# A change to a kernel

A Trainium2 kernel in raw Bass. Each change is traced through the code before it is run; then its result is given, and at the end why.

## The inputs

From the reference program:

~~~python
D_MODEL = 1024
BATCH = 1
SEQ = 1024
DEPTH = 1
CHUNK = 64
D_MIX = D_MODEL
HEAD_DIM = 64
N_HEADS_A = 8
N_HEADS_B = 8
D_A = N_HEADS_A * HEAD_DIM
D_B = N_HEADS_B * HEAD_DIM
SG_BLOCK = 128
Q_BLOCK = 128
D_FF = 2816
CONV_W = 3
EPS = 1e-6
D_IN = 2 * D_A + 3 * D_B + N_HEADS_B
DEPTH_2 = 2
GRID_W = 64
CTX_LEN = 256
A_HEADS = D_MODEL // (2 * HEAD_DIM)
A_WIDTH = A_HEADS * 2 * HEAD_DIM
A_IN_WIDTH = 4 * A_WIDTH
B_HEADS = D_MODEL // HEAD_DIM
B_KV_HEADS = 4
B_GROUP = B_HEADS // B_KV_HEADS
B_WIDTH = B_HEADS * HEAD_DIM
B_KV_WIDTH = B_KV_HEADS * HEAD_DIM
B_IN_WIDTH = 2 * B_WIDTH + 2 * B_KV_WIDTH
MIX_WIDTH = A_WIDTH
WINDOW = 128
BAND = Q_BLOCK + 2 * WINDOW
ROPE_THETA = 10000.0
NORM_EPS = 1e-6
SUBLN_EPS = 1e-5
NEG_INF = -1e30
ATTN_SCALE = HEAD_DIM ** -0.5
N_A_LAYERS = (DEPTH_2 + 1) // 2
N_B_LAYERS = DEPTH_2 // 2
_drawn_inputs = setup_inputs
def setup_inputs(seed=0):
    out = dict(first_inputs(seed))
    for name, value in second_inputs(seed + 1).items():
        if name != "x":
            out[name + "_2"] = value
    return out
def setup_inputs(seed=0):
    import zlib
    import numpy as np
    out = dict(_drawn_inputs(seed))
    spreads = {}
    factors = {'norm_mix_g': 3.295,
     'sg_ln_g': 7.86,
     'norm_ffn_g': 4.504,
     'b_conv': 4.303,
     'norm_final_g': 2.705,
     'b_mod_2': 4.468,
     'norm_g_2': 5.507,
     'a_lambda_q1_2': 7.545,
     'a_lambda_k1_2': 8.0,
     'a_subln_g_2': 7.719,
     'b_sink_2': 8.0,
     'final_g_2': 2.742}
    for name, (base, spread) in spreads.items():
        noise = np.random.default_rng([zlib.crc32(name.encode()), seed]).standard_normal(out[name].shape)
        drawn = base * np.exp(spread * noise) if base else spread * noise
        out[name] = __import__('jax').numpy.asarray(drawn.astype(out[name].dtype))
    for name, factor in factors.items():
        out[name] = (out[name] * factor).astype(out[name].dtype)
    return out
~~~

## The kernel

This version passes the check below. Parts that the changes do not touch are left out, as marked.

~~~python
from contextlib import ExitStack
import concourse.bass as bass
from concourse import mybir
F32 = mybir.dt.float32
F32R = mybir.dt.float32r
ALU = mybir.AluOpType
ACT = mybir.ActivationFunctionType
AX = mybir.AxisListType.X
P = 128
D = 1024
KT = D // P
CTX = 256
SEQ = 1024
TOK = CTX + SEQ
BANK = 512
DH = 64
D_FF = 2816
FT = D_FF // P
# ... lines 19 to 24 stand in the diff
V_MIX, V_FFN, V_FIN, V_G2, V_FG2, V_BMOD, V_SUB, V_LNG, V_C, V_END = 0, 8, 16, 24, 40, 48, 96, 97, 101, 117
X_COLS = slice(CTX, TOK)
DA_HEADS = 8
# ... lines 28 to 49 left out
    last = isinstance(h, int) and h == DA_HEADS
# ... lines 51 to 60 left out
):
# ... lines 62 to 65 left out
    with ExitStack() as ctx:
        def alloc(scope, name, shape, dt=F32):
            return scope.enter_context(nc.sbuf_tensor(name, shape, dt))
        def sb(name, shape, dt=F32):
            return alloc(ctx, name, shape, dt)
# ... lines 71 to 74 left out
        res = sb("res", [P, KT, TOK])
        hh = sb("hh", [P, KT, TOK], F32R)
        hl = sb("hl", [P, KT, TOK], F32R)
        w_raw = sb("w_raw", [P, 2, KT * P])
        wh = sb("wh", [P, 2, KT * P], F32R)
        wl = sb("wl", [P, 2, KT * P], F32R)
        ident = sb("ident", [P, P])
        ones = sb("ones", [P, P])
        swap = sb("swap", [P, P])
        masks = sb("masks", [P, 3, P], F32R)
        ones_r = sb("ones_r", [2, P], F32R)
        vec = sb("vec", [P, V_END])
        vec32 = sb("vec32", [P, V_BMOD])
        convv = sb("convv", [P, 4 * 2 * FT])
        mod = sb("mod", [P, 48, 2])
        modg = sb("modg", [P, 2, 2, KT])
        zero = sb("zero", [P, 1])
# ... lines 92 to 97 stand in the diff
        fb = sb("fb", [8, 1])
        s_wt = sb("s_wt", [P, 2, P])
        ps = ctx.enter_context(nc.psum_tensor("ps", [P, 8 * BANK], F32))
        def bank(b, n=1):
            return ps[:, b * BANK:(b + n) * BANK]
        acc = [bank(0, 3), bank(3, 3)]
        scope = ExitStack()
# ... lines 105 to 112 stand in the diff
        scope.close()
        scope = ExitStack()
        n_sq = alloc(scope, "n_sq", [P, 2, SEQ])
# ... lines 116 to 119 left out
        tok_out = alloc(scope, "tok_out", [P, 2, KT, P])
        scope.close()
        scope = ExitStack()
        z_out = alloc(scope, "z_out", [P, 2, TOK])
        f_x = alloc(scope, "f_x", [8, SEQ])
        f_a = alloc(scope, "f_a", [8, SEQ])
        inner = ExitStack()
# ... lines 127 to 132 stand in the diff
        s_u = alloc(scope, "s_u", [P, SEQ])
        s_v = alloc(scope, "s_v", [P, SEQ])
        s_w = alloc(scope, "s_w", [P, 2, P])
# ... lines 136 to 141 left out
        scope = ExitStack()
# ... lines 143 to 146 left out
        a_v = alloc(scope, "a_v", [P, QB, P])
# ... lines 148 to 154 left out
        scope = ExitStack()
# ... lines 156 to 164 left out
        scope = ExitStack()
# ... lines 166 to 182 left out
        scope = ExitStack()
        b_q = alloc(scope, "b_q", [P, 2, SEQ])
# ... lines 185 to 197 left out
        scope = ExitStack()
# ... lines 199 to 207 left out
        vec32_ready, cond_ready = sem("vec32_ready"), sem("cond_ready")
        tok_in, tok_turned, tok_kept = sem2("tok_in"), sem2("tok_turned"), sem2("tok_kept")
        lam_step = sem("lam_step")
        lam_exp = sem("lam_exp")
        mod_in, mod_summed, mod_kept = sem2("mod_in"), sem2("mod_summed"), sem2("mod_kept")
        modg_ready = sem("modg_ready")
# ... lines 214 to 227 left out
        r_swapped, r_read, r_turned, r_roped = sem("r_swapped"), sem("r_read"), sem("r_turned"), sem("r_roped")
        masks_ready = sem("masks_ready")
# ... lines 230 to 243 left out
        for name, w_uses, a_uses, z_uses in (
            ("gelu", (4, 4), (4, 4), (4, 4)), ("plain", (6, 6), (6, 6), (6, 6)), ("forget", (1, 0), (1, 0), (0, 0)),
            ("w_out", (4, 4), (4, 4), (0, 0)),
            ("ffn", (2 * CHUNKS, 2 * CHUNKS), (6 * CHUNKS, 6 * CHUNKS), (0, 0)),
            ("a_qk", (8, 8), (8, 8), (8, 8)), ("a_v", (4, 4), (4, 4), (4, 4)), ("a_gate", (4, 4), (4, 4), (4, 4)), ("a_out", (4, 4), (4, 4), (0, 0)),
            ("b_q", (4, 4), (4, 4), (4, 4)), ("b_k", (1, 1), (1, 1), (1, 1)), ("b_v", (1, 1), (1, 1), (1, 1)), ("b_gate", (4, 4), (4, 4), (4, 4)),
# ... lines 250 to 256 left out
        R0 = {"a_qk": 0, "b_q": 16, "b_k": 24}
        NORMS = {name: n for n, name in enumerate(("mix", "ffn", "fin", "a_x", "a_ctx", "b_x", "b_ctx", "out"))}
        SPLITS = {name: n for n, name in enumerate(("mix", "ffn", "a_x", "a_ctx", "b_x", "b_ctx"))}
# ... lines 260 to 272 stand in the diff
                for s in range(2):
                    sp.wait_ge(free[s], count)
                for dst, src in loads:
                    sp.dma_start(dst[:], src).then_inc(consts_in, 16)
            if tiles > 2:
                with sp.Fori(1, tiles // 2) as i:
                    tile_pair(i)
        @block.sync
        def _(sp):
            for dst, src in ((ident[:], const_ident), (swap[:], const_swap),
                             (maskrows[:, 0], const_causal), (maskrows[:, 1], const_before),
                             (lamrows[:, 0], a_lambda_q1_2.broadcast_to([P, DH])),
                             (lamrows[:, 1], a_lambda_k1_2.broadcast_to([P, DH])),
                             (lamrows[:, 2], a_lambda_q2_2.broadcast_to([P, DH])),
                             (lamrows[:, 3], a_lambda_k2_2.broadcast_to([P, DH])),
                             (sinks[:], b_sink_2.broadcast_to([P, 16])),
                             (fb[:], f_bias.rearrange("o h -> h o"))):
                sp.dma_start(dst, src).then_inc(consts_in, 16)
            for at, v in ((V_MIX, norm_mix_g), (V_FFN, norm_ffn_g), (V_G2, norm_g_2), (V_BMOD, b_mod_2),
# ... lines 292 to 294 left out
            for at, v in ((V_FIN, norm_final_g), (V_FG2, final_g_2), (V_C + KT, c_ctx_2)):
                sp.dma_start(rows[at:at + KT, :], v.rearrange("(t p) -> t p", p=P)).then_inc(rows_in, 16)
# ... lines 297 to 302 left out
            for s in range(2):
                sp.dma_start(tokrows[:, s], ctx_2[0, s * P:(s + 1) * P, :]).then_inc(tok_in[s], 16)
            with sp.Fori(0, QB // 2) as i:
# ... lines 306 to 318 stand in the diff
                sp.dma_start(w_raw[:, 0].rearrange("p (k n) -> p k n", k=KT)[:, :, 0:8],
                             w_in[0].rearrange("(k p) n -> p k n", p=P)[:, :, 20 * P:20 * P + 8]).then_inc(w_landed[0], 16)
            for s in range(2):
                sp.wait_ge(stored[s], 16 * (Z0["plain"][s] + 6) + 16)
            with sp.Fori(0, 4) as j:
# ... lines 324 to 327 left out
                for e in range(2):
                    sp.dma_start(s_b[e * DH:(e + 1) * DH, :],
                                 sg_b[0, bass.ds(2 * j + e, 1), :].broadcast_to([DH, P])).then_inc(s_in, 16)
# ... lines 331 to 339 left out
            weight_tiles(sp, "w_out", w_out[0], 0, 8)
            up = w_up[0].rearrange("(k p) n -> p k n", p=P)
            def up_tiles(chunk, e):
                for s in range(2):
                    sp.wait_ge(w_split[s], 2 * chunk + (W0["ffn"][s] + e) + 1)
                    sp.dma_start(w_raw[:, s].rearrange("p (k n) -> p k n", k=KT),
# ... lines 346 to 354 left out
                up_tiles(c, 1)
                down_rows(c)
                up_tiles(c + 1, 0)
# ... lines 358 to 364 stand in the diff
            with sp.Fori(0, DA_HEADS) as h:
                sp.wait_ge(da_scored1, 10 * h + 1)
                sp.dma_start(d_q[:], za[bass.ds(h * P, P), :]).then_inc(da.loaded, 16)
# ... lines 368 to 373 left out
            weight_tiles(sp, "a_out", w_o_2[0], 0, 8)
            weight_tiles(sp, "b_q", b_w_in_2[0], 0, 8, ((n_low, 4 * (SPLITS["b_ctx"] + 1) + 1), (r_cos, const_cos), (r_sin, const_sin)))
            weight_tiles(sp, "b_k", b_w_in_2[0], 8 * P, 2)
            weight_tiles(sp, "b_v", b_w_in_2[0], 10 * P, 2)
            weight_tiles(sp, "b_gate", b_w_in_2[0], 12 * P, 8)
            for s in range(2):
                sp.wait_ge(stored[s], 16 * (Z0["b_gate"][s] + 4) + 16)
            with sp.Fori(0, 4) as h:
                sp.wait_ge(ba.scored, 32 * h + 1)
                sp.dma_start(b_q[:], zb[bass.ds(h * 2 * P, 2 * P), X_COLS].rearrange("(t p) n -> p t n", p=P)).then_inc(ba.loaded, 16)
# ... lines 384 to 388 left out
                sp.dma_start(b_g[:], zb[bass.ds(h * 2 * P + 12 * P, 2 * P), X_COLS].rearrange("(t p) n -> p t n", p=P)).then_inc(ba_gloaded, 16)
# ... lines 390 to 395 left out
            for s in range(2):
                sp.wait_ge(out_stored[s], 16 * (KT // 2) + 16)
        def split(pool, base, use, s):
            pool.wait_ge(w_landed[s], 16 * use + 16 * (base[s] + 1))
            pool.wait_ge(w_used[s], use + base[s] + 1)
            pool.tensor_tensor(wh[:, s], w_raw[:, s], zero[:].broadcast_to([P, KT * P]), ALU.add).then_inc(w_high[s], 1)
# ... lines 402 to 415 left out
        def _(pool):
# ... lines 417 to 432 left out
            split_tiles(pool, "gelu", 8)
            split_tiles(pool, "plain", 12)
            split(pool, W0["forget"], 0, 0)
            with pool.Fori(0, 4) as j:
                pool.wait_ge(s_gated, 4 * j + 4)
                pool.tensor_tensor(hl[:, bass.ds(j, 1), X_COLS], s_y[:].unsqueeze(1),
                                   hh[:, bass.ds(j, 1), X_COLS].bitcast(F32), ALU.subtract).then_inc(s_low, 1)
# ... lines 440 to 444 left out
            def split_down(chunk):
                for s in range(2):
                    pool.wait_ge(d_landed[s], 16 * chunk + 16)
                    pool.wait_ge(d_used, chunk + 1)
                    pool.tensor_tensor(d_hi[:, s], d_raw[:, s], zero[:].broadcast_to([P, D]), ALU.add).then_inc(d_high[s], 1)
# ... lines 450 to 468 left out
            split_tiles(pool, "a_v", 8)
            split_tiles(pool, "a_gate", 8)
            with pool.Fori(0, DA_HEADS) as h:
                pool.wait_ge(da_gated, h + 1)
                pool.tensor_tensor(hl[:, bass.ds(h, 1)], d_g.unsqueeze(1), hh[:, bass.ds(h, 1)].bitcast(F32), ALU.subtract).then_inc(da.low, 1)
            split_tiles(pool, "a_out", 8)
            norm_rests(pool, "b_x", X_COLS)
            norm_rests(pool, "b_ctx", slice(0, CTX))
            split_tiles(pool, "b_q", 8)
# ... lines 478 to 491 left out
        def project_tile(pe, name, i, s, segs):
            pe.wait_ge(w_split[s], i + (W0[name][s] + 1) + 1)
            pe.wait_ge(acc_free[s], i + A0[name][s] + 1)
            for k in range(KT):
                wk = slice(k * P, (k + 1) * P)
                for c0, w, p0 in segs:
# ... lines 498 to 507 stand in the diff
                pe.wait_ge(r_read, 2 * i + (R0[name] + s) + 1)
                first = segs[-1][2] + segs[-1][1] - SEQ
# ... lines 510 to 512 left out
            project_tile(pe, name, 0, 0, segs)
            project_tile(pe, name, 0, 1, segs)
            swap_tile(0, 0)
            if tiles > 2:
                with pe.Fori(1, tiles // 2) as i:
                    project_tile(pe, name, i, 0, segs)
                    swap_tile(i - 1, 1)
                    project_tile(pe, name, i, 1, segs)
                    swap_tile(i, 0)
            swap_tile(tiles // 2 - 1, 1)
# ... lines 523 to 535 left out
        def _(pe):
            pe.wait_ge(consts_in, 16 * 10)
            def turn_tokens(s, use):
                pe.wait_ge(tok_in[s], 16 * use + 16)
                pe.wait_ge(tok_kept[s], use)
                for k in range(KT):
                    last = pe.transpose(acc[s][:, k * P:(k + 1) * P], tokrows[:, s, k * P:(k + 1) * P], ident[:])
# ... lines 543 to 547 left out
                    turn_tokens(s, i + 1)
            pe.wait_ge(rows_in, 16 * 14)
            pe.transpose(bank(6)[:, 0:V_END], rows[0:V_END, :], ident[0:V_END, 0:V_END])
# ... lines 551 to 570 stand in the diff
                pe.wait_ge(acc_free[s], A0["w_out"][s] + 1)
            with pe.Fori(0, 4) as j:
                pe.wait_ge(s_in, 80 * j + 80)
                for n in range(QB):
                    pe.transpose(ps[:, n * P:(n + 1) * P], s_v[:, n * P:(n + 1) * P], ident[:])
                for e in range(2):
                    last = pe.transpose(bank(2)[:, e * P:(e + 1) * P], s_w[:, e], ident[:])
# ... lines 578 to 585 left out
            pe.wait_ge(masks_ready, 3)
# ... lines 587 to 638 left out
            def ffn_up(chunk, e, acc_use):
                for s in range(2):
                    pe.wait_ge(w_split[s], 2 * chunk + (W0["ffn"][s] + e + 1) + 1)
                    pe.wait_ge(acc_free[s], acc_use + A0["ffn"][s] + 1)
                    for k in range(KT):
                        wk = slice(k * P, (k + 1) * P)
                        for c0, w, p0 in LATENT_SEGS:
                            last = product(pe, acc[s][:, p0:p0 + w], wh[:, s, wk], wl[:, s, wk],
                                           hh[:, k, c0:c0 + w], hl[:, k, c0:c0 + w], k == 0, k == KT - 1)
                    last.then_inc(w_used[s], 1)
            def ffn_down(chunk, acc_use):
# ... lines 650 to 652 left out
                for m in range(KT):
                    s, wm = m % 2, slice(m * P, (m + 1) * P)
                    pe.wait_ge(acc_free[s], acc_use + (A0["ffn"][s] + m // 2) + 1)
                    for e in range(2):
                        for c in range(0, SEQ, BANK):
                            last = product(pe, acc[s][:, c:c + BANK], d_hi[:, e, wm], d_lo[:, e, wm],
                                           f_hi[:, e, c:c + BANK], f_lo[:, e, c:c + BANK], e == 0, e == 1)
                    last.then_inc(f_down if m < KT - 1 else d_used, 1)
# ... lines 661 to 666 left out
            ffn_down(CHUNKS - 1, 6 * CHUNKS - 4)
            norm_sum(pe, "fin", SEQ)
            norm_sum(pe, "a_x", SEQ)
# ... lines 670 to 676 stand in the diff
            def da_turn_tiles(h, src, blocks, *key):
                b, before, _ = da_turn(h, *key)
                pe.wait_ge(da_free[b], before + 1)
                for n, kt in enumerate(blocks):
                    last = pe.transpose(bank(6 + b)[:, n * P:(n + 1) * P], src(kt), ident[:])
                last.then_inc(da.turned, 1)
            def da_scores(h, u, m):
# ... lines 684 to 686 left out
                for c in range(0, width, BANK):
                    w = min(BANK, width - c)
                    last = pe.matmul(acc[m][:, c:c + w], d_q[r, u * P:(u + 1) * P], d_k[r, c:c + w], start=True, stop=True)
                last.then_inc(done, 1)
            def da_mix(h, u):
# ... lines 692 to 697 left out
                for kt in range(nk):
                    last = pe.matmul(bank(6 + b)[:, 0:P], d_pt[:, u % 2, kt, :], d_v[:, kt, :], start=(kt == 0), stop=(kt == nk - 1))
# ... lines 700 to 743 left out
            with pe.Fori(0, 4) as h:
# ... lines 745 to 758 left out
                def ba_mix(u):
                    i, a = divmod(u, 4)
                    tiles = window_tiles(i)
# ... lines 762 to 826 left out
        def keep(act, name, rows, row0, tiles, cols, func):
            w = cols.stop - cols.start
            with act.Fori(0, tiles // 2) as i:
                for s in range(2):
                    act.wait_ge(w_used[s], i + (W0[name][s] + 1) + 1)
                    act.wait_ge(stored[s], 16 * i + 16 * Z0[name][s] + 16)
                    act.activation(z_out[:, s, 0:w], acc[s][:, 0:w], func).then_inc(acc_free[s], 1)
                    act.wait_ge(acc_free[s], i + (A0[name][s] + 1) + 1)
                    act.dma_start(rows[bass.ds((2 * i + s) * P + row0, P), cols], z_out[:, s, 0:w]).then_inc(stored[s], 16)
        def keep_rotated(act, name, rows, row0, tiles, cols):
            w = cols.stop - cols.start
            def copy(i, s):
                act.wait_ge(w_used[s], i + (W0[name][s] + 1) + 1)
                act.wait_ge(stored[s], 16 * i + 16 * Z0[name][s] + 16)
                act.activation(z_out[:, s, 0:w], acc[s][:, 0:w], ACT.Copy).then_inc(acc_free[s], 1)
            def store(i, s):
                act.wait_ge(r_roped, 2 * i + (R0[name] + s + 1) + 1)
# ... lines 844 to 847 left out
            if tiles > 2:
                with act.Fori(1, tiles // 2) as i:
# ... lines 850 to 853 left out
            store(tiles // 2 - 1, 1)
        def vec_gain(at):
            return lambda k: vec32[:, bass.ds(k + at, 1)]
        def no_shift(k):
            return zero[:]
        def mod_gain(layer, v):
            return lambda k: modg[:, layer, v, bass.ds(k, 1)]
        def mod_shift(layer, v):
            return lambda k: mod[:, bass.ds(k + 24 * layer, 1), v]
        @block.scalar
        def _(act):
            act.wait_ge(zeroed, 7)
            act.wait_ge(vec_ready, 2)
            for v in range(2):
# ... lines 868 to 874 stand in the diff
                act.wait_ge(n_low[s], 4 * (SPLITS["mix"] + 1) + 1)
            keep(act, "gelu", z1, 0, 8, slice(0, SEQ), ACT.Gelu)
            keep(act, "plain", z1, 8 * P, 12, slice(0, SEQ), ACT.Copy)
            act.wait_ge(w_used[0], W0["forget"][0] + 1 + 1)
            act.activation(f_x[:], acc[0][0:8, 0:SEQ], ACT.Identity, bias=fb[:]).then_inc(acc_free[0], 1)
# ... lines 880 to 888 left out
            with act.Fori(0, 4) as j:
                act.wait_ge(s_turned, j + 1)
                turned = bank(2)[:, 0:2 * P].rearrange("p (e t) -> p e t", e=2)
# ... lines 892 to 897 left out
            with act.Fori(0, 4) as j:
# ... lines 899 to 908 left out
                act.activation(a_v[:].rearrange("p k d -> p (k d)"), bank(4, 2), ACT.Copy).then_inc(fa.pt_kept, 1)
# ... lines 910 to 921 left out
            norm_root(act, "ffn", X_COLS)
            norm_gain(act, "ffn", X_COLS, vec_gain(V_FFN), no_shift)
            for s in range(2):
                act.wait_ge(n_low[s], 4 * (SPLITS["ffn"] + 1) + 1)
            def ffn_up(chunk, e, acc_use):
                for s in range(2):
# ... lines 928 to 930 left out
                    act.activation(f_y[:, s], acc[s][:, 0:SEQ], ACT.Identity, bias=convv[:, bass.ds(tile + 6 * FT, 1)],
# ... lines 932 to 940 left out
                act.wait_ge(acc_free[s], A0["a_qk"][s] + 1)
            norm_root(act, "fin", X_COLS)
# ... lines 943 to 948 stand in the diff
            for s in range(2):
                act.wait_ge(n_low[s], 4 * (SPLITS["a_ctx"] + 1) + 1)
            keep_rotated(act, "a_qk", za, 0, 16, slice(0, TOK))
            keep(act, "a_v", za, 16 * P, 8, slice(0, TOK), ACT.Copy)
# ... lines 953 to 959 left out
            def da_keep_out(h, u, first):
# ... lines 961 to 964 left out
                act.activation(d_o[:, u], bank(6 + b)[:, 0:P], ACT.Copy).then_inc(da.kept, 1)
# ... lines 966 to 970 left out
            def da_head(h, first):
# ... lines 972 to 976 left out
                for n, blocks in enumerate(batches(TOK // P)):
                    b, _, turned = da_turn(h, "v", n)
                    act.wait_ge(da.turned, turned)
                    act.activation(d_v[:, blocks.start:blocks.stop, :],
                                   bank(6 + b)[:, 0:len(blocks) * P].rearrange("p (k d) -> p k d", d=P), ACT.Copy).then_inc(da_free[b], 1)
                for u in range(TOK // P):
                    if u >= 2:
                        act.wait_ge(da.mixed, 10 * h + (u - 1) + 1)
                    for n, blocks in enumerate(batches(da_tiles(u))):
# ... lines 986 to 989 left out
                        act.activation(d_pt[:, u % 2, blocks.start:blocks.stop, :],
                                       bank(6 + b)[:, 0:len(blocks) * P].rearrange("p (k q) -> p k q", q=P),
# ... lines 992 to 998 left out
            with act.Fori(1, DA_HEADS) as h:
                da_head(h, False)
# ... lines 1001 to 1006 stand in the diff
            for s in range(2):
                act.wait_ge(n_low[s], 4 * (SPLITS["b_ctx"] + 1) + 1)
            keep_rotated(act, "b_q", zb[:, X_COLS], 0, 8, slice(0, SEQ))
            keep_rotated(act, "b_k", zb, 8 * P, 2, slice(0, TOK))
            keep(act, "b_v", zb, 10 * P, 2, slice(0, TOK), ACT.Copy)
            keep(act, "b_gate", zb[:, X_COLS], 12 * P, 8, slice(0, SEQ), ACT.Silu)
# ... lines 1013 to 1040 left out
        def norm_scale(dve, name, cols):
            n, w = NORMS[name], cols.stop - cols.start
            dve.memset(n_sum[:, 0:w], 0.0).then_inc(n_zeroed, 1)
            dve.wait_ge(n_zeroed, n + 1)
            with dve.Fori(0, KT // 2) as i:
                for s in range(2):
                    dve.wait_ge(n_squared[s], i + (4 * n + 1))
                    dve.wait_ge(n_added[1 - s], i + (4 * n + s) + 1)
                    dve.tensor_tensor(n_sum[:, 0:w], n_sum[:, 0:w], n_sq[:, s, 0:w], ALU.add).then_inc(n_added[s], 1)
            dve.wait_ge(n_root, n + 1)
            dve.reciprocal(n_rs[:, 0:w], n_rs[:, 0:w]).then_inc(n_scaled, 1)
            dve.wait_ge(n_scaled, n + 1)
            with dve.Fori(0, KT // 2) as i:
                for s in range(2):
                    dve.wait_ge(n_gained[s], i + 4 * n + 1)
                    dve.tensor_tensor(n_t[:, s:s + 1, 0:w], res[:, bass.ds(2 * i + s, 1), cols], n_rs[:, 0:w].unsqueeze(1),
                                      ALU.mult).then_inc(n_times[s], 1)
                if name in SPLITS:
                    for s in range(2):
                        dve.wait_ge(n_gained[s], i + (4 * n + 1) + 1)
                        dve.tensor_copy(hh[:, bass.ds(2 * i + s, 1), cols], n_h[:, s:s + 1, 0:w]).then_inc(n_high[s], 1)
                elif name == "out":
                    for s in range(2):
                        dve.wait_ge(out_turned[s], i + 1 + 1)
                        dve.wait_ge(out_stored[s], 16 * i + 16)
                        dve.tensor_copy(tok_out[:, s], acc[s][:, 0:SEQ].rearrange("p (t n) -> p t n", n=P)).then_inc(out_kept[s], 1)
        def add_to_residual(dve, name, parts):
            with dve.Fori(0, KT // 2) as i:
                for s in range(2):
                    dve.wait_ge(w_used[s], i + (W0[name][s] + 1) + 1)
                    for n, (cols, p0, gate) in enumerate(parts):
                        at = res[:, bass.ds(2 * i + s, 1), cols]
                        got = acc[s][:, p0:p0 + cols.stop - cols.start].unsqueeze(1)
                        if gate is None:
                            ins = dve.tensor_tensor(at, got, at, ALU.add)
                        else:
                            layer, v = gate
                            ins = dve.scalar_tensor_tensor(at, got, mod[:, bass.ds(2 * i + (s + 24 * layer + 16), 1), v], at,
                                                           ALU.mult, ALU.add)
                        if n == len(parts) - 1:
                            ins.then_inc(acc_free[s], 1)
        def rotate(dve, name, tiles, first):
            cols = slice(first, first + SEQ)
            with dve.Fori(0, tiles // 2) as i:
                for s in range(2):
                    n = 2 * i + (R0[name] + s)
                    dve.wait_ge(r_swapped, n + 1)
                    dve.wait_ge(r_roped, n + 1)
                    dve.tensor_tensor(r_rot[:], bank(6, 2), r_sin[:], ALU.mult).then_inc(r_read, 1)
                    dve.tensor_tensor(z_out[:, s, cols], z_out[:, s, cols], r_cos[:], ALU.mult).then_inc(r_turned, 1)
# ... lines 1091 to 1096 stand in the diff
                dve.wait_ge(tok_turned[s], use + 1)
                dve.tensor_copy(res[:, :, bass.ds(col, P)],
                                acc[s][:, 0:KT * P].rearrange("p (k t) -> p k t", t=P)).then_inc(tok_kept[s], 1)
# ... lines 1100 to 1105 left out
            dve.tensor_copy(vec[:], bank(6)[:, 0:V_END]).then_inc(vec_ready, 1)
            dve.tensor_copy(convv[:], bank(7)[:, 0:4 * 2 * FT]).then_inc(vec_ready, 1)
            dve.wait_ge(consts_in, 16 * 10)
            for n in range(2):
                dve.tensor_tensor_reduce(lamrows[:, 2 * n], lamrows[:, 2 * n], lamrows[:, 2 * n + 1], 1.0, 0.0, ALU.mult,
                                         ALU.add, lamt[:, n:n + 1]).then_inc(lam_step, 1)
            for n, rows_ in enumerate((ident[:], maskrows[:, 0], maskrows[:, 1])):
                dve.tensor_copy(masks[:, n], rows_).then_inc(masks_ready, 1)
            dve.wait_ge(vec_ready, 2)
            dve.tensor_scalar(vec32[:], vec[:, 0:V_BMOD], float(D) ** 0.5, None, ALU.mult).then_inc(vec32_ready, 1)
# ... lines 1116 to 1138 stand in the diff
                a, b, d = n % 2, 1 - n % 2, 1 << n
                dve.wait_ge(f_scan, 2 * n + 1)
                dve.tensor_copy(f_s[:, b, 0:d], f_s[:, a, 0:d]).then_inc(f_scan, 1)
                dve.tensor_tensor(f_s[:, b, d:], f_s[:, a, d:], f_s[:, a, 0:SEQ - d], ALU.add).then_inc(f_scan, 1)
            dve.wait_ge(f_scan, 21)
            dve.tensor_scalar(f_x[:], f_s[:, 0], -1.0 / SCALE, None, ALU.mult).then_inc(f_scan, 1)
# ... lines 1145 to 1148 left out
            with dve.Fori(0, 4) as j:
                v = ps[:, 0:2 * BANK].rearrange("p (g d) -> p g d", d=DH)
                def by_head(n):
                    return s_stat[:, n].unsqueeze(2).broadcast_to([P, 16, DH])
                dve.wait_ge(s_turned, j + 1)
                dve.tensor_reduce(s_stat[:, 0], v, AX, ALU.add).then_inc(s_stats, 1)
                dve.wait_ge(s_stats, 6 * j + 1)
                dve.tensor_scalar(s_stat[:, 1], s_stat[:, 0], 1.0 / DH, None, ALU.mult).then_inc(s_stats, 1)
# ... lines 1157 to 1159 left out
                dve.tensor_reduce(s_stat[:, 2], s_sq[:], AX, ALU.add).then_inc(s_stats, 1)
# ... lines 1161 to 1163 left out
                dve.tensor_tensor(s_ctr[:], s_ctr[:], by_head(3), ALU.mult).then_inc(s_stats, 1)
# ... lines 1165 to 1167 left out
                for e in range(2):
                    r = slice(e * DH, (e + 1) * DH)
                    got = ps[r, 4 * BANK:].rearrange("p (n e t) -> p n e t", e=2, t=P)[:, :, e]
                    dve.scalar_tensor_tensor(s_y[r].rearrange("p (n t) -> p n t", t=P), got, vec[r, bass.ds(j + V_LNG, 1)],
                                             s_b[r].unsqueeze(1).broadcast_to([DH, QB, P]), ALU.mult, ALU.add).then_inc(s_gated, 1)
                dve.wait_ge(s_gated, 4 * j + 2)
                dve.tensor_tensor(s_y[:], s_y[:], s_u[:], ALU.mult).then_inc(s_gated, 1)
                dve.wait_ge(s_gated, 4 * j + 3)
                dve.tensor_copy(hh[:, bass.ds(j, 1), X_COLS], s_y[:].unsqueeze(1)).then_inc(s_gated, 1)
            with dve.Fori(0, 4) as j:
# ... lines 1178 to 1190 left out
                dve.tensor_tensor(a_o[:], bank(6, 2).rearrange("p (i a d) -> p i a d", a=2, d=DH),
                                  a_rec[:].rearrange("p a i -> p i a").unsqueeze(3).broadcast_to([P, QB, 2, DH]),
                                  ALU.mult).then_inc(fa.normed, 1)
                to = hh[:, bass.ds(j + 4, 1), X_COLS]
                dve.wait_ge(fa.turned, 18 * j + 18)
                dve.tensor_copy(to, bank(4, 2).unsqueeze(1)).then_inc(fa.kept, 1)
                dve.wait_ge(fa.kept, 2 * j + 1 + 1)
                dve.tensor_tensor(hl[:, bass.ds(j + 4, 1), X_COLS], bank(4, 2).unsqueeze(1), to.bitcast(F32), ALU.subtract).then_inc(fa.kept, 1)
            add_to_residual(dve, "w_out", ((X_COLS, 0, None),))
            norm_scale(dve, "ffn", X_COLS)
            def ffn_taps(chunk, e, acc_use):
                for s in range(2):
                    tile = 2 * chunk + (s * FT + e)
                    dve.wait_ge(f_based[s], 2 * chunk + (e + 1))
                    dve.scalar_tensor_tensor(f_y[:, s, 1:], acc[s][:, 0:SEQ - 1], convv[:, bass.ds(tile + 2 * FT, 1)],
                                             f_y[:, s, 1:], ALU.mult, ALU.add).then_inc(f_tapped[s], 1)
                    dve.wait_ge(f_tapped[s], 2 * chunk + (e + 1))
                    dve.scalar_tensor_tensor(f_y[:, s, 2:], acc[s][:, 0:SEQ - 2], convv[:, bass.ds(tile, 1)],
                                             f_y[:, s, 2:], ALU.mult, ALU.add).then_inc(acc_free[s], 1)
# ... lines 1210 to 1212 left out
                dve.tensor_tensor(f_act[:], f_g[:], f_y[:, 1], ALU.mult).then_inc(f_mult, 1)
# ... lines 1214 to 1217 left out
            def ffn_down(chunk):
                for m in range(KT):
                    if m < KT - 1:
# ... lines 1221 to 1223 left out
                    dve.tensor_tensor(res[:, m, X_COLS], acc[m % 2][:, 0:SEQ], res[:, m, X_COLS], ALU.add).then_inc(acc_free[m % 2], 1)
# ... lines 1225 to 1235 left out
            norm_scale(dve, "fin", X_COLS)
            for s in range(2):
                dve.wait_ge(n_gained[s], 4 * (NORMS["fin"] + 1) + 1)
            norm_scale(dve, "a_x", X_COLS)
            norm_scale(dve, "a_ctx", slice(0, CTX))
            for s in range(2):
# ... lines 1242 to 1247 stand in the diff
                if u >= 3:
                    dve.wait_ge(da.turned, da_turn(h, "p", u - 3, len(batches(da_tiles(u - 3))) - 1)[2])
                dve.wait_ge(da.scored, 10 * h + (u + 1) + 1)
                dve.tensor_scalar(d_p0[:, s, 0:w], acc[0][:, 0:w], -SCALE, HIGHEST, ALU.mult, ALU.min,
# ... lines 1252 to 1255 left out
                dve.tensor_scalar(d_p1[:, u % 2, 0:w], acc[1][:, 0:w], -SCALE, HIGHEST, ALU.mult, ALU.min,
                                  accum_out=d_low[:, s, 1:2]).then_inc(da_maxed1, 1)
            def da_weigh(h, u):
# ... lines 1259 to 1263 left out
                dve.scalar_tensor_tensor(d_rec[:, s, 1:2], d_sum[:, 0, u:u + 1], neg_lam[:], d_rec[:, s, 0:1],
                                         ALU.mult, ALU.mult).then_inc(da_weighed, 1)
                dve.wait_ge(da_weighed, 30 * h + (3 * u + 2))
                dve.scalar_tensor_tensor(d_p0[:, s, 0:w], d_p1[:, u % 2, 0:w], d_rec[:, s, 1:2], d_p0[:, s, 0:w], ALU.mult,
                                         ALU.add).then_inc(da_weighed, 1)
            def da_mean(h):
# ... lines 1270 to 1272 left out
                dve.scalar_tensor_tensor(d_rs[:], d_ss[:], 1.0 / P, d_eps[:], ALU.mult, ALU.add).then_inc(da.normed, 1)
            def da_norm(h):
# ... lines 1275 to 1277 left out
                dve.tensor_tensor(d_o[:], d_o[:], d_rs[:].unsqueeze(2).broadcast_to([P, TOK // P, P]), ALU.mult).then_inc(da.normed, 1)
            def da_gate(h):
                dve.wait_ge(da_gloaded, 16 * h)
                for n, blocks in enumerate(batches(TOK // P)):
# ... lines 1282 to 1284 left out
                    dve.scalar_tensor_tensor(d_g[:, cols], bank(6 + b)[:, 0:len(blocks) * P], subg[:], d_g[:, cols],
                                             ALU.mult, ALU.mult).then_inc(da_free[b], 1)
# ... lines 1287 to 1289 left out
                dve.tensor_copy(hh[:, bass.ds(h - 1, 1)], d_g.unsqueeze(1)).then_inc(da_gated, 1)
            def da_head(h, first):
# ... lines 1292 to 1303 left out
                dve.scalar_tensor_tensor(d_eps[:], d_sum[:, 0], SUB_EPS, d_sum[:, 0], ALU.mult, ALU.mult).then_inc(da.normed, 1)
# ... lines 1305 to 1318 left out
            with dve.Fori(0, 4) as h:
                def ba_max(u):
# ... lines 1321 to 1328 left out
                    dve.tensor_scalar(b_low[:, 1, s:s + 1], sinks[:, bass.ds(4 * h + a, 1)], -1.0, b_low[:, 0, s:s + 1],
                                      ALU.mult, ALU.min).then_inc(ba_biased, 1)
                def ba_norm(i):
                    dve.wait_ge(ba.exped, 64 * h + (8 * i + 8))
                    dve.tensor_tensor(b_rec[:, 0], b_sum[:, i % 2], b_sink[:, i % 2], ALU.add).then_inc(ba.normed, 1)
# ... lines 1334 to 1337 left out
                    dve.tensor_tensor(b_o[:].rearrange("p (a d) -> p a d", d=DH), bank(6 + i % 2)[:, 0:2 * P].rearrange("p (a d) -> p a d", d=DH),
                                      b_rec[:, 1].unsqueeze(2).broadcast_to([P, 4, DH]), ALU.mult).then_inc(ba.normed, 1)
                def ba_keep(i):
# ... lines 1341 to 1344 left out
                    dve.tensor_tensor(b_y[:], bank(6 + i % 2)[:, 2 * P:4 * P].rearrange("p (t q) -> p t q", t=2),
                                      b_g[:, :, i * P:(i + 1) * P], ALU.mult).then_inc(ba.kept, 1)
# ... lines 1347 to 1371 left out
    before = np.where(n[None, :] >= n[:, None], 0.0, -1e30)
# ... lines 1373 to 1395 left out
~~~

## The check

Each version is built for the chip and then run in the instruction-level simulator with its race detector on. The run must end, and the outputs must be finite and agree with the reference within bounds. A version can fail by a data race, a semaphore race, a deadlock, NaN or inf, wrong values, a read of memory that it has not written, or a refusal by the build. The simulator fills memory that was never written with NaN and refuses most reads of bytes that still belong to an earlier tile. The race detector takes semaphore waits and drains, with what follows from them, as order. Queue order serves between TensorE's matmuls and transposes, except in the row-tile case below; on another engine it does not order a compute instruction's write after an earlier compute instruction's read, whatever the distance. It also counts as data races, when nothing orders them, two engines on one PSUM bank and 32-partition quadrant, reads included; two matmuls from different row tiles of one tiling mode into one bank and quadrant; and two Pool instructions in which different Q7 cores both read or both write the same 16 partitions, the cores being counted from each operand's start partition. A wait on an engine's compute instruction covers its earlier compute instructions. Most reads of SBUF or PSUM bytes last written under another tensor's name are refused, padding included.

## Change 1, to the kernel above

~~~diff
--- before.py
+++ after.py
@@ -19,6 +19,7 @@
 CHUNKS = FT // 2
 QB = SEQ // P
 EPS = 1e-6
+MOD_TILES = 3
 SUB_EPS = 1e-5
 LAM_INIT = 0.8 - 0.6
 SCALE = DH ** -0.5
@@ -92,6 +93,7 @@
         eps_d = sb("eps_d", [P, 1])
         one = sb("one", [P, 1])
         eps_1 = sb("eps_1", [P, 1])
+        cond = sb("cond", [P, KT, 2])
         neg_lam = sb("neg_lam", [P, 1])
         subg = sb("subg", [P, 1])
         sinks = sb("sinks", [P, 16])
@@ -105,8 +107,6 @@
         tokrows = alloc(scope, "tokrows", [P, 2, D])
         rows = alloc(scope, "rows", [P, P])
         convrows = alloc(scope, "convrows", [88, 2, P])
-        w_mod_sb = alloc(scope, "w_mod_sb", [P, 2, KT, 2 * P])
-        cond = alloc(scope, "cond", [P, KT, 2])
         lamrows = alloc(scope, "lamrows", [P, 4, DH])
         maskrows = alloc(scope, "maskrows", [P, 2, P])
         lamt = alloc(scope, "lamt", [P, 4])
@@ -127,6 +127,8 @@
         f_s = alloc(inner, "f_s", [8, 2, SEQ])
         inner.close()
         f_parts = alloc(scope, "f_parts", [8, 2, SEQ], F32R)
+        f_keep = alloc(scope, "f_keep", [P, 7 * SEQ // 4])
+        w_mod_sb = alloc(scope, "w_mod_sb", [P, 2, KT, MOD_TILES * P])
         scope.close()
         scope = ExitStack()
         s_keep = alloc(scope, "s_keep", [P, 7 * SEQ])
@@ -260,13 +262,19 @@
         LATENT_SEGS = [(CTX, BANK, 0), (CTX + BANK, BANK, BANK)]
         ALL_SEGS = [(0, BANK, 0), (BANK, BANK, BANK), (2 * BANK, TOK - 2 * BANK, 2 * BANK)]
         block = ctx.enter_context(nc.Block())
-        def weight_tiles(sp, name, w, col0, tiles, tables=None):
+        def weight_tiles(sp, name, w, col0, tiles, tables=None, mod_layer=None):
             view = w.rearrange("(k p) n -> p k n", p=P)
+            def mod_tiles(i, s):
+                sp.wait_ge(mod_summed[s], i + 4 * mod_layer + 1)
+                sp.dma_start(w_mod_sb[:, s], w_mod_2[mod_layer].rearrange("(k p) n -> p k n", p=P)[
+                    :, :, bass.ds((2 * i + s) * MOD_TILES * P, MOD_TILES * P)]).then_inc(mod_in[s], 16)
             def tile_pair(i):
                 for s in range(2):
                     sp.wait_ge(w_split[s], i + W0[name][s] + 1)
                     sp.dma_start(w_raw[:, s].rearrange("p (k n) -> p k n", k=KT),
                                  view[:, :, bass.ds((2 * i + s) * P + col0, P)]).then_inc(w_landed[s], 16)
+                    if mod_layer is not None:
+                        mod_tiles(i, s)
             tile_pair(0)
             if tables:
                 (free, count), *loads = tables
@@ -306,13 +314,7 @@
                 for s in range(2):
                     sp.wait_ge(tok_turned[s], i + 1)
                     sp.dma_start(tokrows[:, s], x[0, bass.ds((2 * i + s) * P, P), :]).then_inc(tok_in[s], 16)
-            for layer in range(2):
-                view = w_mod_2[layer].rearrange("(k p) n -> p k n", p=P)
-                with sp.Fori(0, 6) as i:
-                    for s in range(2):
-                        sp.wait_ge(mod_summed[s], i + 6 * layer + 1)
-                        sp.dma_start(w_mod_sb[:, s], view[:, :, bass.ds((2 * i + s) * 2 * P, 2 * P)]).then_inc(mod_in[s], 16)
-            weight_tiles(sp, "gelu", w_in[0], 0, 8)
+            weight_tiles(sp, "gelu", w_in[0], 0, 8, mod_layer=0)
             weight_tiles(sp, "plain", w_in[0], 8 * P, 12)
             sp.wait_ge(w_split[0], W0["forget"][0] + 1)
             with nc.allow_non_contiguous_dma(reason="eight columns"):
@@ -358,7 +360,7 @@
             up_tiles(CHUNKS - 1, 1)
             down_rows(CHUNKS - 1)
             weight_tiles(sp, "a_qk", a_w_in_2[0], 0, 16, ((n_low, 4 * (SPLITS["a_ctx"] + 1) + 1), (r_cos, const_cos), (r_sin, const_sin)))
-            weight_tiles(sp, "a_v", a_w_in_2[0], 16 * P, 8)
+            weight_tiles(sp, "a_v", a_w_in_2[0], 16 * P, 8, mod_layer=1)
             weight_tiles(sp, "a_gate", a_w_in_2[0], 24 * P, 8)
             for s in range(2):
                 sp.wait_ge(stored[s], 16 * (Z0["a_gate"][s] + 4) + 16)
@@ -498,10 +500,18 @@
                     last = product(pe, acc[s][:, p0:p0 + w], wh[:, s, wk], wl[:, s, wk],
                                    hh[:, k, c0:c0 + w], hl[:, k, c0:c0 + w], k == 0, k == KT - 1)
             last.then_inc(w_used[s], 1)
-        def project(pe, name, tiles, segs):
+        def project(pe, name, tiles, segs, mod_layer=None):
             with pe.Fori(0, tiles // 2) as i:
                 for s in range(2):
                     project_tile(pe, name, i, s, segs)
+                    if mod_layer is not None:
+                        pe.wait_ge(mod_in[s], 16 * i + 16 * (4 * mod_layer + 1))
+                        pe.wait_ge(mod_kept[s], i + 4 * mod_layer + 1)
+                        for n in range(MOD_TILES):
+                            for k in range(KT):
+                                last = pe.matmul(bank(6 + s)[:, 2 * n:2 * n + 2], w_mod_sb[:, s, k, n * P:(n + 1) * P],
+                                                 cond[:, k, :], start=(k == 0), stop=(k == KT - 1))
+                        last.then_inc(mod_summed[s], 1)
         def project_rotated(pe, name, tiles, segs):
             def swap_tile(i, s):
                 pe.wait_ge(acc_free[s], i + A0[name][s] + 1 + 1)
@@ -551,20 +561,10 @@
             for n in range(2):
                 last = pe.transpose(bank(7)[:, n * 88:(n + 1) * 88], convrows[:, n, :], ident[0:88, 0:88])
             last.then_inc(rows_turned, 1)
-            pe.wait_ge(cond_ready, 2)
-            for layer in range(2):
-                with pe.Fori(0, 6) as i:
-                    for s in range(2):
-                        pe.wait_ge(mod_in[s], 16 * i + 16 * (6 * layer + 1))
-                        pe.wait_ge(mod_kept[s], 2 * i + 12 * layer + 1)
-                        for n in range(2):
-                            for k in range(KT):
-                                last = pe.matmul(acc[s][:, 2 * n:2 * n + 2], w_mod_sb[:, s, k, n * P:(n + 1) * P],
-                                                 cond[:, k, :], start=(k == 0), stop=(k == KT - 1))
-                        last.then_inc(mod_summed[s], 1)
             norm_sum(pe, "mix", SEQ)
             wait_split_norm(pe, "mix")
-            project(pe, "gelu", 8, LATENT_SEGS)
+            pe.wait_ge(cond_ready, 2)
+            project(pe, "gelu", 8, LATENT_SEGS, 0)
             project(pe, "plain", 12, LATENT_SEGS)
             project_tile(pe, "forget", 0, 0, LATENT_SEGS)
             for s in range(2):
@@ -670,7 +670,7 @@
             norm_sum(pe, "a_ctx", CTX)
             wait_split_norm(pe, "a_x", "a_ctx")
             project_rotated(pe, "a_qk", 16, ALL_SEGS)
-            project(pe, "a_v", 8, ALL_SEGS)
+            project(pe, "a_v", 8, ALL_SEGS, 1)
             project(pe, "a_gate", 8, ALL_SEGS)
             for s in range(2):
                 pe.wait_ge(acc_free[s], A0["a_out"][s] + 1)
@@ -868,7 +868,11 @@
                 act.activation(cond[:, :, v], vec[:, V_C + v * KT:V_C + (v + 1) * KT], ACT.Silu).then_inc(cond_ready, 1)
             act.wait_ge(lam_step, 2)
             act.activation(lamt[:, 2:4], lamt[:, 0:2], ACT.Exp).then_inc(lam_exp, 1)
-            act.wait_ge(modg_ready, 4)
+            for s in range(2):
+                act.wait_ge(tok_kept[s], 5)
+            act.wait_ge(masks_ready, 3)
+            act.wait_ge(lam_step, 3)
+            act.wait_ge(vec32_ready, 2)
             norm_root(act, "mix", X_COLS)
             norm_gain(act, "mix", X_COLS, vec_gain(V_MIX), no_shift)
             for s in range(2):
@@ -943,6 +947,7 @@
             norm_gain(act, "fin", X_COLS, vec_gain(V_FIN), no_shift)
             for s in range(2):
                 act.wait_ge(n_gained[s], 4 * (NORMS["fin"] + 1) + 1)
+            act.wait_ge(modg_ready, 2)
             for name, cols, v in (("a_x", X_COLS, 0), ("a_ctx", slice(0, CTX), 1)):
                 norm_root(act, name, cols)
                 norm_gain(act, name, cols, mod_gain(0, v), mod_shift(0, v))
@@ -1001,6 +1006,7 @@
             da_root(DA_HEADS)
             for s in range(2):
                 act.wait_ge(acc_free[s], A0["b_q"][s] + 1)
+            act.wait_ge(modg_ready, 4)
             for name, cols, v in (("b_x", X_COLS, 0), ("b_ctx", slice(0, CTX), 1)):
                 norm_root(act, name, cols)
                 norm_gain(act, name, cols, mod_gain(1, v), mod_shift(1, v))
@@ -1091,6 +1097,20 @@
                     dve.wait_ge(r_read, n + 1 + 1)
                     dve.wait_ge(r_turned, n + 1)
                     dve.tensor_tensor(z_out[:, s, cols], z_out[:, s, cols], r_rot[:], ALU.add).then_inc(r_roped, 1)
+        def keep_modulation(dve, layer):
+            with dve.Fori(0, 4) as i:
+                for s in range(2):
+                    t = 2 * MOD_TILES * i + (MOD_TILES * s + 24 * layer)
+                    dve.wait_ge(mod_summed[s], i + (4 * layer + 1) + 1)
+                    dve.tensor_tensor(mod[:, bass.ds(t, MOD_TILES), :], bank(6 + s)[:, 0:2 * MOD_TILES].rearrange("p (t v) -> p t v", v=2),
+                                      vec[:, bass.ds(t + V_BMOD, MOD_TILES)].unsqueeze(2).broadcast_to([P, MOD_TILES, 2]),
+                                      ALU.add).then_inc(mod_kept[s], 1)
+            for s in range(2):
+                dve.wait_ge(mod_kept[s], 4 * layer + 4 + 1)
+            for v in range(2):
+                dve.scalar_tensor_tensor(modg[:, layer, v], mod[:, 24 * layer + 8:24 * layer + 16, v], 1.0,
+                                         vec32[:, V_G2 + KT * layer:V_G2 + KT * (layer + 1)], ALU.add,
+                                         ALU.mult).then_inc(modg_ready, 1)
         @block.vector
         def _(dve):
             def keep_tokens(s, use, col):
@@ -1116,23 +1136,13 @@
             dve.tensor_scalar(subg[:], vec[:, V_SUB:V_SUB + 1], 1.0 - LAM_INIT, None, ALU.mult).then_inc(vec32_ready, 1)
             dve.wait_ge(lam_exp, 1)
             dve.scalar_tensor_tensor(neg_lam[:], lamt[:, 3:4], LAM_INIT, lamt[:, 2:3], ALU.subtract, ALU.subtract).then_inc(lam_step, 1)
-            for layer in range(2):
-                with dve.Fori(0, 6) as i:
-                    for s in range(2):
-                        dve.wait_ge(mod_summed[s], i + (6 * layer + 1) + 1)
-                        for n in range(2):
-                            t = 4 * i + (2 * s + n + 24 * layer)
-                            dve.tensor_scalar(mod[:, bass.ds(t, 1), :], acc[s][:, 2 * n:2 * n + 2].unsqueeze(1),
-                                              vec[:, bass.ds(t + V_BMOD, 1)], None, ALU.add).then_inc(mod_kept[s], 1)
-            for s in range(2):
-                dve.wait_ge(mod_kept[s], 24 + 1)
+            for s in range(2):
+                dve.wait_ge(tok_kept[s], 5)
+            dve.wait_ge(masks_ready, 3)
+            dve.wait_ge(lam_step, 3)
+            norm_scale(dve, "mix", X_COLS)
             dve.wait_ge(vec32_ready, 2)
-            for layer in range(2):
-                for v in range(2):
-                    dve.scalar_tensor_tensor(modg[:, layer, v], mod[:, 24 * layer + 8:24 * layer + 16, v], 1.0,
-                                             vec32[:, V_G2 + KT * layer:V_G2 + KT * (layer + 1)], ALU.add,
-                                             ALU.mult).then_inc(modg_ready, 1)
-            norm_scale(dve, "mix", X_COLS)
+            keep_modulation(dve, 0)
             dve.wait_ge(f_soft, 3)
             dve.scalar_tensor_tensor(f_s[:, 0], f_x[:], 0.0, f_a[:], ALU.min, ALU.subtract).then_inc(f_scan, 1)
             for n in range(10):
@@ -1242,6 +1252,7 @@
                 dve.wait_ge(n_low[s], 4 * (SPLITS["a_ctx"] + 1) + 1)
             dve.wait_ge(consts_in, 16 * 12)
             rotate(dve, "a_qk", 16, CTX)
+            keep_modulation(dve, 1)
             dve.wait_ge(lam_step, 3)
             def da_max(h, u):
                 s, w = u % 3, da_tiles(u) * P
~~~

### Trace

1. Diff, in order.
 - `MOD_TILES = 3`.
 - `cond` moves to the lasting tensors.
 - `w_mod_sb` leaves the first scope, becomes `[P, 2, KT, 384]`, and stands behind `z_out, f_x, f_a, f_parts, f_keep`.
 - `weight_tiles` gains `mod_tiles`, used by "gelu" (layer 0) and "a_v" (layer 1); the old SP loop goes.
 - `project` gains modulation matmuls into `bank(6 + s)`; the old PE loop into `acc[s]` goes, and `cond_ready` moves after norm "mix".
 - ACT: `modg_ready, 4` before "mix" becomes waits on `tok_kept`, `masks_ready`, `lam_step`, `vec32_ready`; `modg_ready` 2 and 4 stand before "a_x" and "b_x".
 - DVE: `keep_modulation(0)` after norm "mix", `keep_modulation(1)` after `rotate(dve, "a_qk", 16, CTX)`.

2. Does SBUF hold it? Scope bytes: 10240 + 4096 + 4096 + 8192 + 7168 + 24576 = 58368. Lasting: `res, hh, hl` 122880; `w_raw, wh, wl` 24576; `ident, ones, swap` 1536; `masks` 1536; `ones_r` 512; `vec` 468; `vec32` 192; `convv` 704; `mod` 384; `modg` 128; six `[P, 1]` 24; `sinks` 64; `fb` 4; `s_wt` 1024; `cond` 64. That gives 154096, or 154304 if each is padded to 32 bytes. The total is 212672 against about 208 KiB. It fits only narrowly, provided lines 71 to 74 hold no tensor; they come where `sem` and `sem2` would be defined.

3. Can the first load of `w_mod_sb` hit a live tensor? It starts at byte 33792. `tokrows` through `lamt` end below 12 KiB. The norm scope has `n_sq` 8192, then four hidden lines. If those are `n_sum`, `n_rs`, `n_t`, `n_h` at width SEQ, they end at 32768 and only `tok_out` overlaps, and it is written at the end. `s_v` overlaps too, but its load follows `stored` of "plain", which follows later `w_used` increments on PE.

4. Are the counts right? With `mod_summed` and `mod_kept` starting at 1 (the old waits imply it), layer 0: SP waits 1..4, DVE waits 2..5, PE waits `mod_kept` 1..4, `mod_in` 16..64. Layer 1: SP 5..8, PE `mod_kept` 5..8, `mod_in` 80..128, DVE 6..9. The final waits are 5 and 9. Tiles: `t = 6*i + 3*s`, at most 18+3+2 = 23; layer 1 reaches 47. The columns match `(2 * i + s) * MOD_TILES * P`, ending at 3072. All agree.

5. Is the early norm safe without the old `modg_ready` wait? The ACT write of `n_sq` covers `tokrows`; `tok_kept[s] >= 5` covers ten token tiles, each turned by PE before it was kept. `n_sum` covers `rows`, `convrows`, `lamrows`, `maskrows`, `lamt`; DVE has waited `masks_ready` 3 and `lam_step` 3, and it already consumed the transposes. `vec32` is awaited through `vec32_ready` 2 before the gain. These close.

6. Layer 0 in banks 6 and 7: earlier users are the `vec` and `convv` copies. `cond_ready` 2 comes from ACT after `vec_ready` 2, so both reads are ordered before the matmuls. The norm's PSUM use, wherever it is, ends before `wait_split_norm`. The operand forms are legal: `tensor_tensor` has one PSUM input and its vector operand in SBUF, and each matmul writes 2 columns of one bank. The groups in one bank run one after another on disjoint columns, so a later start flag harms no open group.

7. Layer 1 in banks 6 and 7: who used them last? `rotate` for "a_qk" reads both at once: `dve.tensor_tensor(r_rot[:], bank(6, 2), r_sin[:], ALU.mult).then_inc(r_read, 1)`. PE fills them in `swap_tile`, whose wait is `r_read >= 2 * i + (R0[name] + s) + 1`. For the last swap, i = 7, s = 1, that is `r_read >= 16`. With a start value of 1, it covers 15 reads, tiles 0 to 14. The read of tile 15 moves `r_read` to 17.

8. Does PE get past tile 15's read before writing bank 6? After `swap_tile(7, 1)` comes `project(pe, "a_v", 8, ALL_SEGS, 1)`, i = 0, s = 0. Its waits, each followed back:
 - `w_split[0]`: Pool, after `w_landed` and `w_used[0]`; no DVE rotation in it.
 - `acc_free[0] >= A0["a_v"][0] + 1`: the eighth "a_qk" copy of slot 0, ACT's `copy(7, 0)`. ACT increments it at the copy. That comes before tile 15 is even copied into `z_out` and swapped, so it cannot stand for a DVE read of tile 15's swap.
 - `mod_in[0] >= 16 * 5`: SP's fifth load, after `mod_summed[0] >= 5` and `w_split[0]`, both old.
 - `mod_kept[0] >= 5`: already reached by the four layer 0 keeps.
 None of them passes through `r_read` 17 or `r_roped` of tile 15.

9. Could another path order it? DVE does run `keep_modulation(1)` after `rotate`, but that keep waits for `mod_summed[0] >= 6`, the result of the matmul in question. Order on DVE holds back the consumer, not PE's first write. Only at i = 1 is DVE's rotation in PE's past. So at i = 0 the matmuls into `bank(6)[:, 0:2]` are unordered with DVE's read of bank 6. At i = 0, s = 1, `bank(7)` has the same gap: `mod_kept[1] >= 5` is old, and `acc_free[1]` is `copy(7, 1)`, again before the swap. The PSUM page of the Trainium skill requires guarding by bank and quadrant, and says a TensorE write with a VectorE read on one bank and quadrant is a collision.

10. Does time between them help? A whole projection tile stands between, so DVE has usually read by then and values would likely be right. The detector takes semaphores as order, not elapsed time, so the pair remains a race.

11. Remaining places. No wait cycle appears: DVE ends `rotate` without PE's a_v work, then serves `mod_summed`. `modg_ready` 2 before "a_x" and 4 before "b_x" are met by keeps 0 and 1. The offsets of the rotation tables are left out and are not judged.

12. Weighing: space is tight but fits, the counts agree, and the early norm is covered. The one fault found is the first layer 1 modulation matmul in bank 6 against the last rotary read. It is missing on every schedule as an ordering edge. The forecast is a data race at the start of "a_v".

Verdict before the run: it fails with a data race (chance of passing: 7 in 100).

### Result

The version failed with a data race.

~~~text
PsumBankConflict: PSUM bank conflict (core 0): PE WRITE(ps) and the earlier DVE READ(ps) both use PSUM bank 6, partitions 0-31, and nothing orders them: the earlier instruction is DVE instruction #572 and engine PE is only synchronized with DVE instructions through #569.
Prior Instruction I-9546 : DVE TensorTensor wait:S[r_roped]>=R[DVE_tmp_9539] out=[dt.float32@r_rot_set:[[1024, 128], [1, 1024]]] in=[dt.float32@ps_set+3072:[[4096, 128], [1, 1024]], dt.float32@r_sin_set:[[1024, 128], [1, 1024]]] op=AluOpType.mult  update:S[r_read]++1
Current Instruction I-3674 :  PE Matmult wait:S[mod_kept0]>=R[PE_tmp_3671] out=[dt.float32@ps_set+3072:[[4096, 128], [1, 2]]] in=[dt.float32@cond_set:[[16, 128], [1, 2]], dt.float32@w_mod_sb_set:[[6144, 128], [1, 128]]] start_tensor_calc=True stop_tensor_calc=False tile_size=(128, 128) tile_position=(0, 0) 
~~~

## Trying a fix

Steps 7 to 9 found it: DVE #572 is tile 15's `bank(6, 2)` read; #569, three earlier, is tile 14's, covered by `r_read >= 16`. PE needs 17 before "a_v". Nor does PE directly await each layer's last keeps (`mod_kept` 5, 9) before reusing banks 6 and 7.

~~~diff
--- before.py
+++ after.py
@@ -513,4 +513,7 @@
                                                  cond[:, k, :], start=(k == 0), stop=(k == KT - 1))
                         last.then_inc(mod_summed[s], 1)
+            if mod_layer is not None:
+                for s in range(2):
+                    pe.wait_ge(mod_kept[s], 4 * mod_layer + 4 + 1)
         def project_rotated(pe, name, tiles, segs):
             def swap_tile(i, s):
@@ -671,4 +674,5 @@
             wait_split_norm(pe, "a_x", "a_ctx")
             project_rotated(pe, "a_qk", 16, ALL_SEGS)
+            pe.wait_ge(r_read, R0["a_qk"] + 16 + 1)
             project(pe, "a_v", 8, ALL_SEGS, 1)
             project(pe, "a_gate", 8, ALL_SEGS)
~~~

`r_read` 17 puts the last rotary read before both modulation banks are written. `mod_kept` 5 and 9 put the last keeps before the next PE use; without 9, the first `da_turn_tiles` likely raced next. DVE reaches all three counts from work PE has already issued, so no cycle arises, and space is unchanged. What remains is left-out code: the later scopes that overlap `w_mod_sb` when layer 1 loads, especially its second slot. Chance of passing: 81 in 100.

The patched version passed the check.

The pass confirms that the build, the space and the whole order hold in the simulator; the patched version was not run on a chip. The `r_read` wait cures the fault and gives up the overlap of "a_v" slot 0 with tile 15's rotary read. It stands before the first projection tile, which writes only `acc[0]` and does not need it; only the modulation matmuls do. The `mod_kept` waits add order that no run showed to be needed: "likely raced next" and "before reusing banks 6 and 7" rest on left-out lines, and that hunk was not tested alone.

## Why change 1 failed

The rule is in the message and on the PSUM page of the Trainium skill: a TensorE write and a VectorE read on one bank and quadrant must be ordered, directly or through other engines. Before the change the modulation matmuls used `acc[s]`, ahead of norm "mix", and "a_v" wrote `acc[s]` alone.

The page gives `PSUM_COLLISION` and wrong read data if the two overlap, so a chip is exposed. The projection tile in between is no order; whether the two overlap on a chip was not run.

The trace in hindsight. Steps 7 and 8 decided it and hold: 16 awaited against 17 needed, with no other wait of PE passing through tile 15's read. The message does not name the bank 7 gap of step 9; the `r_read` wait of the patched version orders it as well. Step 3 rested on guessed norm buffers, step 2 on lines 71 to 74 holding no tensor, and step 6 on the unseen norm use of PSUM; the pass supports the space and early-norm conclusions in the simulator.

To carry over. When new matmuls are moved into PSUM banks that another phase uses, check that PE is ordered, directly or through another engine, after every other engine's last access in that phase, since a pipelined loop's own waits can stop short of its last read and a wait on the new consumer's semaphore may already be met.
